# A change to a kernel

A Trainium2 kernel in Tile. Each change is traced through the code before it is run; then its result is given, and at the end why.

## The inputs

From the reference program:

~~~python
D_MODEL = 1024
BATCH = 1
SEQ = 512
DEPTH = 1
GRID_W = 64
CTX_LEN = 256
NA_HEAD_DIM = 64
N_NA_HEADS = (D_MODEL // 2) // NA_HEAD_DIM
NA_WIDTH = N_NA_HEADS * NA_HEAD_DIM
NA_WIN_H = 8
NA_WIN_W = 16
NA_QBLOCK_W = 16
NA_KSPAN_W = NA_QBLOCK_W + NA_WIN_W
ROPE_BASE = 10000.0
HG_DK = 128
HG_DV = 128
N_HG_HEADS = (D_MODEL // 2) // HG_DV
HG_KEY_WIDTH = N_HG_HEADS * HG_DK
HG_WIDTH = N_HG_HEADS * HG_DV
HG_CHUNK = 32
MIX_WIDTH = NA_WIDTH + HG_WIDTH
IN_COLS = 3 * NA_WIDTH + 3 * HG_KEY_WIDTH + 2 * HG_WIDTH
N_EXPERTS = 16
EC_CAPACITY_FACTOR = 2
D_EXPERT = ((8 * D_MODEL // 3 + 63) // 64) * 64
RMS_EPS = 1e-6
kernel_name = 'hybrid_na_hgrn2_ec_diffusion_block'
_drawn_inputs = setup_inputs
def setup_inputs(seed: int = 0) -> dict:
    key = jax.random.key(seed)
    ks = jax.random.split(key, 19)
    nrm = jax.random.normal
    d = D_MODEL
    f32 = jnp.float32
    return {
        'x': nrm(ks[0], (BATCH, SEQ, d), f32),
        'c': nrm(ks[1], (BATCH, d), f32),
        'ctx': nrm(ks[2], (BATCH, CTX_LEN, d), f32),
        'c_ctx': nrm(ks[3], (d,), f32),
        'w_mod': 0.5 * d ** -0.5 * nrm(ks[4], (DEPTH, d, 6 * d), f32),
        'b_mod': 0.01 * nrm(ks[5], (DEPTH, 6 * d), f32),
        'g_pre1': 1.0 + 0.05 * nrm(ks[6], (DEPTH, d), f32),
        'g_post1': 1.0 + 0.05 * nrm(ks[7], (DEPTH, d), f32),
        'g_pre2': 1.0 + 0.05 * nrm(ks[8], (DEPTH, d), f32),
        'g_post2': 1.0 + 0.05 * nrm(ks[9], (DEPTH, d), f32),
        'w_in': d ** -0.5 * nrm(ks[10], (DEPTH, d, IN_COLS), f32),
        'w_out': MIX_WIDTH ** -0.5 * nrm(ks[11], (DEPTH, MIX_WIDTH, d), f32),
        'na_rpb': 0.1 * nrm(ks[12], (DEPTH, N_NA_HEADS, 2 * NA_WIN_H - 1, 2 * NA_WIN_W - 1), f32),
        'hg_lb_logits': 0.5 * nrm(ks[13], (DEPTH + 1, HG_KEY_WIDTH), f32),
        'hg_norm': 1.0 + 0.05 * nrm(ks[14], (DEPTH, HG_DV), f32),
        'w_router': d ** -0.5 * nrm(ks[15], (DEPTH, d, N_EXPERTS), f32),
        'w_gate': d ** -0.5 * nrm(ks[16], (DEPTH, N_EXPERTS, d, D_EXPERT), f32),
        'w_up': d ** -0.5 * nrm(ks[17], (DEPTH, N_EXPERTS, d, D_EXPERT), f32),
        'w_down': D_EXPERT ** -0.5 * nrm(ks[18], (DEPTH, N_EXPERTS, D_EXPERT, d), f32),
    }
def setup_inputs(seed=0):
    import zlib
    import numpy as np
    out = dict(_drawn_inputs(seed))
    spreads = {}
    factors = {'g_post2': 3.807, 'na_rpb': 3.149}
    for name, (base, spread) in spreads.items():
        noise = np.random.default_rng([zlib.crc32(name.encode()), seed]).standard_normal(out[name].shape)
        drawn = base * np.exp(spread * noise) if base else spread * noise
        out[name] = jnp.asarray(drawn.astype(out[name].dtype))
    for name, factor in factors.items():
        out[name] = (out[name] * factor).astype(out[name].dtype)
    return out
~~~

## The kernel

This version passes the check below. Parts that the changes do not touch are left out, as marked.

~~~python
from contextlib import ExitStack
import numpy as np
import concourse.bass as bass
import concourse.tile as tile
from concourse import mybir
from concourse._compat import with_exitstack
F32 = mybir.dt.float32
F32R = mybir.dt.float32r
U32 = mybir.dt.uint32
I32 = mybir.dt.int32
AF = mybir.ActivationFunctionType
OP = mybir.AluOpType
PSUM = bass.MemoryType.PSUM
D = 1024
KT = D // 128
SEQ = 512
CTX = 256
NT = SEQ + CTX
GW = 64
NCB = 4
HG = 4
CH = 32
NE = 16
CAP = 64
DE = 2752
EPS = 1e-6
BIG = 1e30
COLS = {"qn": 0, "kn": 512, "vn": 1024, "qh": 1536, "zf": 2048, "zb": 2560, "ih": 3072, "gh": 3584}
C_ID = 0
C_IOTA = 128
C_RC = C_IOTA + 64
C_RS = C_RC + 512
C_WIN = C_RS + 512
C_MF = C_WIN + 96
C_MB = C_MF + 128
C_XF = C_MB + 128
C_XB = C_XF + 192
NCONST = C_XB + 192
N_SMALL = 48
# ... lines 40 to 46 left out
    pos = np.where((dd < 32)[:, None], (t // GW)[None, :], (t % GW)[None, :]).astype(np.float32)
# ... lines 48 to 52 left out
    for v, (j, c0) in enumerate(((0, 0), (1, 8), (3, 32))):
# ... lines 54 to 60 left out
    same = s // CH == k // CH
# ... lines 62 to 72 left out
def earlier():
    p = np.arange(128)
    r, q = (p // 16)[:, None], p[:, None]
    rt, qt = (p // 16)[None, :], p[None, :]
    m = [rt <= r] * 3 + [qt < q] + [rt < r] * 3
    return np.stack(m, axis=1).astype(np.float32)
def token_order():
    p = np.arange(128)
    return np.concatenate([(p // 16) * GW + 16 * j + p % 16 for j in range(4)])
@with_exitstack
def moe_block(ctx: ExitStack, tc: tile.TileContext, I, out, dbg=None):
    nc = tc.nc
    dbg = dbg or {}
    V, S, G, T = nc.vector, nc.scalar, nc.gpsimd, nc.tensor
    def pool(name, bufs=1, side=None, space=None):
        kw = {"reuse_waits": "tile"}
        if side:
            kw["side"] = side
        if space:
            kw["space"] = space
        cm = tc.tile_pool(name=name, bufs=bufs, **kw)
        return cm, cm.__enter__()
    def close(cm):
        cm.__exit__(None, None, None)
    dram = tc.dram_tile
    NSLOT = 18
    heap_cm, heap = pool("heap", side="left")
    def big(shape, name, dt=F32):
        return heap.tile(list(shape), dt, name=name, tag="h8", bufs=NSLOT)
    ps = ctx.enter_context(tc.tile_pool(name="ps", bufs=1, space=PSUM))
    def pst(shape, tag, bufs):
        return ps.tile(list(shape), F32, name=tag, tag=tag, bufs=bufs)
    def mmt(shape=(128, 512)):
        return pst(shape, "mm", 2)
    def aux(shape=(128, 512)):
        return pst(shape, "aux", 4)
    def otl(shape=(128, 512)):
        return pst(shape, "o", 2)
    side, side2 = [], []
    def tick(n=1, of=side):
        for _ in range(n):
            while of:
                try:
                    next(of[0])
                    break
                except StopIteration:
                    of.pop(0)
    def slot(n=3):
        tick(n)
        tick(1, side2)
    def drain():
        while side2:
            tick(1, side2)
        while side:
            tick()
    cst_cm, cst = pool("cst", side="left")
    cc = cst.tile([128, C_RC], F32, name="cc")
    small = cst.tile([128, N_SMALL], F32, name="small")
    nc.sync.dma_start(small, I["small"])
    nc.sync.dma_start(cc, I["consts"][:, 0:C_RC])
    ident = cc[:, C_ID:C_ID + 128]
    pm05 = cst.tile([128, 8], F32, name="pm05")
    G.memset(pm05, -0.5)
    sc32 = cst.tile([128, KT, 32], F32, name="sc32")
    G.memset(sc32, 0.0)
    zero1 = cst.tile([128, 1], F32, name="zero1")
    G.memset(zero1, 0.0)
    zero = zero1.to_broadcast([128, 256])
    one1 = cst.tile([128, 1], F32, name="one1")
    G.memset(one1, 1.0)
    one_r = one1.to_broadcast([128, 256])
    rows = big((128, 2, 2, 512), "rows")
    G.memset(rows, 0.0)
    onec = cst.tile([128, 2], F32, name="onec")
    G.memset(onec, 0.0)
    G.memset(onec[0:64, 1:2], 1.0)
    thirty = cst.tile([128, 2], F32, name="thirty")
    G.memset(thirty, D ** 0.5)
    G.memset(thirty[64:128, 0:1], 1.0)
    def rnorm_of(ss0, ss1, rs):
        V.tensor_scalar(rs, ss0, ss1, D * EPS, op0=OP.add, op1=OP.add)
        G.tensor_tensor(rs, rs, pm05[:, 0:1], op=OP.pow)
    def rstd_of(ss, rs, n, of=D):
        V.tensor_scalar(rs, ss, 1.0 / of, EPS, op0=OP.mult, op1=OP.add)
        G.tensor_tensor(rs, rs, pm05[:, 0:n], op=OP.pow)
    e_cm, ep = pool("early", side="right")
    xt = []
    def load_x(i):
        if i % 2 == 0:
            load_x.two = big((128, 2, D), f"x{i}")
        x = load_x.two[:, i % 2]
        src = I["x"][i * 128:(i + 1) * 128, :] if i < 4 else I["ctx"][(i - 4) * 128:(i - 3) * 128, :]
        nc.sync.dma_start(x, src)
        xt.append(x)
# ... lines 167 to 175 left out
    def load(u):
        if u < len(ulist):
            name, half = ulist[u]
            c0 = COLS[name] + 256 * half
            raws[u] = big((128, KT, 256), "wraw")
            nc.sync.dma_start(raws[u], I["w_in"][:, c0:c0 + 256].rearrange("(k p) c -> p k c", p=128))
    def split(u):
        if u < len(ulist):
            raw = raws.pop(u)
            hi = big((128, KT, 256), "whi", F32R)
            lo = big((128, KT, 256), "wlo", F32R)
            S.activation(hi, raw, AF.Copy)
            V.tensor_sub(lo, raw, hi.bitcast(F32))
            wparts[u] = hi, lo
    def begin(u):
        split(u + 1)
        load(u + 2)
        return wparts.pop(u)
    load(0)
    sgc = cst.tile([128, 16], F32, name="sgc")
# ... lines 196 to 198 left out
    ss = cst.tile([128, 6], F32, name="ss")
    rs = cst.tile([128, 6], F32, name="rs")
    junk = ep.tile([128, D], F32, name="junk")
    def norm_x(i):
        S.activation(junk, xt[i], AF.Square, accum_out=ss[:, i:i + 1])
        rstd_of(ss[:, i:i + 1], rs[:, i:i + 1], 1)
        V.tensor_scalar(xt[i], xt[i], rs[:, i:i + 1], None, op0=OP.mult)
    def load_half(b):
        wm = []
        for k in range(KT):
            if k % 2 == 0:
                wm2 = big((128, 2, 2, 512), "wm")
            wm.append(wm2[:, k % 2])
            nc.sync.dma_start(wm[k], I["w_mod"][k * 128:(k + 1) * 128, 0:2048].rearrange(
                "p (n c) -> p n c", n=2)[:, :, 512 * b:512 * b + 512])
        return wm
    def mod_half(pm, wm, k):
        for n in range(4):
            T.matmul(pm[32 * n:32 * n + 32, :], sc32[:, k, :], wm[k][:, n // 2, (n % 2) * 256:(n % 2) * 256 + 256],
                     start=(k == 0), stop=(k == KT - 1), tile_position=(0, 32 * n))
# ... lines 219 to 225 left out
    xT = [ep.tile([128, NT], F32, name=f"xT{k}") for k in range(KT)]
# ... lines 227 to 235 left out
    tab = big((128, NCONST - C_RC), "tab")
    nc.sync.dma_start(tab, I["consts"][:, C_RC:])
    def const(c, n):
        return tab[:, c - C_RC:c - C_RC + n]
    modT = cst.tile([128, 2, 16], F32, name="modT")
    hs = cst.tile([128, 2, 8], F32, name="hs")
    def mod_columns(b, pm):
        m1 = ep.tile([128, 256], F32, name=f"m1{b}")
# ... lines 244 to 248 left out
            def at(a):
                return a.rearrange("p (v b n q) -> p b v q n", v=2, b=2, n=2)[:, b]
# ... lines 251 to 255 left out
    hc = [big((128, 8, 256), f"hc{i}", F32R) for i in range(2)]
    def hT(i, k, t0, t1):
        if t0 < 512:
            return hl[i][k // 4][:, k % 4, t0:t1]
        return hc[i][:, k, t0 - 512:t1 - 512]
    def modulated(s, ks, t0, t1):
        for k in ks:
            x = xT[k][:, t0:t1]
            V.tensor_scalar(x, x, hs[:, s, k:k + 1], modT[:, s, k:k + 1], op0=OP.mult, op1=OP.add)
        for k in ks:
            x = xT[k][:, t0:t1]
            S.activation(hT(0, k, t0, t1), x, AF.Copy)
            V.tensor_sub(hT(1, k, t0, t1), x, hT(0, k, t0, t1).bitcast(F32))
    gate = big((128, 4, HG, 128), "gate")
    p2 = [[mmt((128, 2, 256)) for _ in range(2)], [aux((128, 2, 256)) for _ in range(2)]]
    def w2(u):
        return wparts[u]
    def gates(u, k):
        for n, (wx, hx) in enumerate(((0, 0), (1, 0), (0, 1))):
            for t in range(4):
                T.matmul(p2[u][t // 2][:, t % 2], hT(hx, k, t * 128, t * 128 + 128), w2(u)[wx][:, k, :],
                         start=(k == 0 and n == 0 and t % 2 == 0), stop=(k == KT - 1 and n == 2),
                         skip_group_check=True)
# ... lines 279 to 295 left out
        for t2 in range(2):
# ... lines 297 to 311 left out
    lb = cst.tile([128, HG], F32, name="lb")
    omlb = cst.tile([128, HG], F32, name="omlb")
    lt = cst.tile([128, 4, HG], F32, name="lt")
# ... lines 315 to 321 left out
    V.tensor_scalar(omlb, lb, -1.0, 1.0, op0=OP.mult, op1=OP.add)
    def feat(w, f, t0, t1):
        p = mmt((128, t1 - t0))
        a = slice(f * 128, f * 128 + 128)
        n = 0
        for k in range(KT):
            for wx, hx in ((0, 0), (0, 1), (1, 0)):
                T.matmul(p, w[wx][:, k, a], hT(hx, k, t0, t1), start=(n == 0), stop=(n == 3 * KT - 1))
                n += 1
        return p
    def toks(w, t0, p):
        n = 0
        for k in range(KT):
            for wx, hx in ((0, 0), (0, 1), (1, 0)):
                T.matmul(p, hT(hx, k, t0, t0 + 128), w[wx][:, k, :], start=(n == 0), stop=(n == 3 * KT - 1))
                n += 1
    for i in range(2):
        nc.sync.dma_start(rows[0:97:32, i], I["rows"][i])
    modd = dram([2, 4, 512], F32, name="modd")
    def mod_rest(rows):
        for b in range(2):
            part = big((128, 2048), "part")
# ... lines 344 to 363 left out
    hgn = gp.tile([128, 128], F32, name="hgn")
    nc.sync.dma_start(hgn, I["hg_norm"].to_broadcast([128, 128]))
    mixh = big((128, HG, 4, 128), "mixh")
    side2.append(mod_rest(rows))
    rows = None
    def t2k(name, shape=(128, 512)):
        return gp.tile(list(shape), F32, name=name, tag="t2k", bufs=6)
# ... lines 371 to 375 left out
    at = []
    for d in range(2):
        a = gp.tile([128, 4, 128], F32, name=f"at{d}")
# ... lines 379 to 382 left out
    rst = gp.tile([128, 512], F32, name="rst")
    G.memset(rst, 1.0)
    G.memset(rst[:, 0:512:CH], 0.0)
    def block_order(dst, src):
        return dst.rearrange("p j (r q) -> p r j q", q=16), src.rearrange("p (r j q) -> p r j q", r=8, j=4)
    def chunks(a):
        return a.rearrange("p (n c) -> p n c", c=CH)
    def hgrn_head(h, fks, q, v):
        X = {}
        for d in range(2):
            X[d] = {}
        for d in range(2):
            x, fk = X[d], fks[d]
            x["bb"] = bb = gp.tile([128, NT], F32, name="bb", bufs=2)
# ... lines 397 to 404 left out
        for d in range(2):
# ... lines 406 to 408 left out
            x["kd"] = kd = gp.tile([128, NT], F32, name="kd", bufs=2)
# ... lines 410 to 413 left out
        for d in range(2):
            x, fk = X[d], fks[d]
            ee, kd = x["ee"], x["kd"]
            x["qx"] = qx = gp.tile([128, 4, 224], F32, name="qx", bufs=2)
# ... lines 418 to 421 left out
            e = gp.tile([128, 4, 4], F32, name="e", bufs=2)
            pre = gp.tile([128, 4, 4], F32, name="pre", bufs=2)
            suf = gp.tile([128, 4, 4], F32, name="suf", bufs=2)
            x["dt"] = dt_ = gp.tile([128, 4], F32, name="dt", bufs=2)
# ... lines 426 to 479 left out
        for d in range(2):
# ... lines 481 to 487 left out
            x["kT"] = kT = gp.tile([128, 5, 128], F32, name="kT", bufs=1)
# ... lines 489 to 513 left out
        so = gp.tile([128, 4], F32, name="so", bufs=2)
        ro = gp.tile([128, 4], F32, name="ro", bufs=2)
# ... lines 516 to 526 left out
        dst, src = block_order(mixh[:, h], pY)
        V.tensor_copy(dst, src)
        yield
    def hgrn_pair(pr, fk, qs, vs):
        S.preload_act_table_set("natural_log_exp_and_others")
        for f in range(2):
            yield from hgrn_head(2 * pr + f, [fk[0][f], fk[1][f]], qs[f], vs[:, :, f * 128:(f + 1) * 128])
    for pr in range(2):
# ... lines 535 to 537 left out
        for f in range(2):
            q = gp.tile([128, 4, 128], F32, name="q", bufs=4)
# ... lines 540 to 546 left out
        for t2 in range(3):
# ... lines 548 to 553 left out
        for d in range(2):
            w = begin(u)
            u += 1
            for f in range(2):
                k_ = gp.tile([128, NT], F32, name="fk", bufs=4)
# ... lines 559 to 570 left out
    rc = const(C_RC, 512)
    rsn = const(C_RS, 512)
    swap = [(i + 16) % 32 for i in range(32)]
    def rope(src, tile2):
        t1 = tile2("rp1")
        t2 = tile2("rp2")
        V.stream_shuffle(t2, src, mask=swap)
        V.tensor_mul(t1, src, rc)
        G.tensor_mul(t2, t2, rsn)
        return t1, t2
    krot = big((128, 4, 512), "krot")
    kvc = big((128, 2, 4, 256), "kvc")
    kctx = kvc[:, 0]
# ... lines 584 to 601 left out
        for t2 in range(3):
# ... lines 603 to 617 left out
    close(g_cm)
    k_cm, keep = pool("keep", side="right")
    bef = keep.tile([128, 7, 128], F32, name="bef")
    nc.sync.dma_start(bef, I["bef"])
    before = [bef[:, 3 - j:7 - j].rearrange("p b c -> p (b c)") for j in range(4)]
    n_cm, np_ = pool("na", side="right")
    ve = big((128, 4, 512), "ve")
    vo = big((128, 3, 512), "vo")
# ... lines 626 to 628 left out
    def wout(k2):
        raw = big((128, 2, D), "woraw")
        nc.sync.dma_start(raw, I["w_out"][k2 * 256:(k2 + 1) * 256, :].rearrange("(k p) c -> p k c", p=128))
        hi = big((128, 2, D), "wohi", F32R)
        lo = big((128, 2, D), "wolo", F32R)
        S.activation(hi, raw, AF.Copy)
        V.tensor_sub(lo, raw, hi.bitcast(F32))
        return hi, lo
    def outproj(p, lhs, w, n):
        m = 0
        for wx, lx in ((0, 0), (1, 0), (0, 1)):
            for k in range(4):
                T.matmul(p, lhs[lx][:, k], w[k // 2][wx][:, k % 2, n * 512:(n + 1) * 512],
                         start=(m == 0), stop=(m == 11))
                m += 1
    qpl = big((128, 4, 4, 128), "qpl")
    qrot = big((128, 4, 4, 128), "qrot")
    def n2k(name):
        return np_.tile([128, 512], F32, name=name, tag="s", bufs=5)
    for half in range(2):
        w = begin(u)
        u += 1
        for f in range(2):
            hp = 2 * half + f
            p = feat(w, f, 0, 512)
            qs_ = n2k("qsc")
            S.activation(qs_, p, AF.Copy, scale=-0.125)
            t1, t2 = rope(qs_, n2k)
            dst, a1 = block_order(qrot[:, hp], t1)
            _, a2 = block_order(qrot[:, hp], t2)
            for j in range(4):
                G.tensor_add(dst[:, :, j], a1[:, :, j], a2[:, :, j])
            dst, a1 = block_order(qpl[:, hp], qs_)
            S.activation(dst, a1, AF.Copy)
    rpb = np_.tile([128, 8, 272], F32, name="rpb")
    nc.sync.dma_start(rpb, I["rpb"])
    wr = np_.tile([128, KT, NE], F32, name="wr")
    nc.sync.dma_start(wr, I["w_router"].rearrange("(k p) e -> p k e", p=128))
    mhi = big((128, HG, 4, 128), "mhi", F32R)
    mlo = big((128, HG, 4, 128), "mlo", F32R)
    S.activation(mhi, mixh, AF.Copy)
    V.tensor_sub(mlo, mixh, mhi.bitcast(F32))
    mixh = None
    res2 = [big((128, 2, D), f"res{i}") for i in range(2)]
    res = [res2[j // 2][:, j % 2] for j in range(4)]
    def out_state(mhi, mlo):
        wo = [wout(2), wout(3)]
        for j in range(4):
            for n in range(2):
                p = mmt()
                outproj(p, (mhi[:, :, j], mlo[:, :, j]), wo, n)
                S.activation(res[j][:, n * 512:(n + 1) * 512], p, AF.Copy)
                yield
    side.append(out_state(mhi, mlo))
    mhi = mlo = None
    affs = cst.tile([128, 4, NE], F32, name="affs")
    vt = [[ve[:, 0], ve[:, 1]], [vo[:, 0], vo[:, 1]], [vo[:, 1], vo[:, 2]], [ve[:, 2], ve[:, 3]]]
    pos = {}
    biases = [np_.tile([128, 512], F32, name=f"bias{i}") for i in range(2)]
    for b in biases:
        G.memset(b[:, 256:512], 0.0)
    def att_a(j, h):
        c0 = (0, 8, 24, 32)[j]
        off = (16, 8, 8, 0)[j]
        var = (0, 1, 1, 2)[j]
        win = const(C_WIN + 32 * var, 32)
        hp, pa = h // 2, slice(64 * (h % 2), 64 * (h % 2) + 64)
        bias = biases[h % 2]
        G.tensor_sub(bias[:, 0:256].rearrange("p (b r c) -> p r b c", b=4, r=8),
                     win[:, None, :].to_broadcast([128, 8, 32]).rearrange("p r (b c) -> p r b c", c=8),
                     rpb[:, h, off:off + 256].rearrange("p (r b c) -> p r b c", r=8, b=4))
        p = aux()
        kw = krot[pa, hp].rearrange("p (r b c) -> p b r c", r=8, b=8)[:, c0 // 8:c0 // 8 + 4]
        T.matmul(p[:, 0:256], qrot[pa, hp, j], kw, start=True, stop=True)
        T.matmul(p[:, 256:512], qpl[pa, hp, j], kctx[pa, hp], start=True, stop=True)
        s = n2k("s")
        mn = np_.tile([128, 4], F32, name="mn", bufs=4)
        V.tensor_tensor_reduce(out=s, in0=p, in1=bias, op0=OP.add, op1=OP.min, scale=1.0, scalar=3e38,
                               accum_out=mn[:, 1:2])
        S.activation(s, s, AF.Exp, scale=-1.0, bias=mn[:, 1:2], accum_out=mn[:, 2:3])
        return s, mn
    def att_n(s, mn):
        V.reciprocal(mn[:, 3:4], mn[:, 2:3])
        V.tensor_scalar(s, s, mn[:, 3:4], None, op0=OP.mult)
    def att_b(s):
        pT = aux((128, 4, 128))
        for i in range(4):
            T.transpose(pT[:, i], s[:, i * 128:(i + 1) * 128], ident)
        sT = np_.tile([128, 4, 128], F32, name="sT", bufs=3)
        S.activation(sT, pT, AF.Copy)
        return sT
    def att_c(j, h, sT):
        if h == 0:
            pos[j] = otl((128, 4, 128))
        hp, pa = h // 2, slice(64 * (h % 2), 64 * (h % 2) + 64)
        for i in range(4):
            vv = vt[j][i] if i < 2 else vc[:, i - 2]
            T.matmul(pos[j][pa, hp], vv[:, h * 64:(h + 1) * 64], sT[:, i], start=(i == 0), stop=(i == 3))
    wo_na = []
    gs = [big((128, 2, D), f"gs{i}") for i in range(2)]
    g1, sh2, s2 = gs[0][:, 0], gs[0][:, 1], gs[1][:, 0]
    def gain(t, v):
        src = modd.rearrange("b (v h) c -> (b v) (h c)", v=2)[v:v + 1]
        nc.sync.dma_start(t, src.to_broadcast([128, D]))
    for t, v in ((g1, 0), (sh2, 1), (s2, 2)):
        gain(t, v)
    cr = cst.tile([128, NE], F32, name="cr")
    shT = np_.tile([128, KT, 128], F32, name="hT2", bufs=1)
    def shift_logits():
        for k4 in range(2):
            pT = aux((128, 4, 128))
            for i in range(4):
                T.transpose(pT[:, i], sh2[:, (4 * k4 + i) * 128:(4 * k4 + i + 1) * 128], ident)
            V.tensor_copy(shT[:, 4 * k4:4 * k4 + 4], pT)
        yield
        pr_ = aux((128, NE))
        for k in range(KT):
            T.matmul(pr_, shT[:, k], wr[:, k], start=(k == 0), stop=(k == KT - 1))
        V.tensor_copy(cr, pr_)
        yield
# ... lines 749 to 751 left out
    def project(j, hp):
        if hp == 0:
            if not wo_na:
                wo_na.extend([wout(0), wout(1)])
            early[j] = ([np_.tile([128, 4, 128], F32R, name=nm, bufs=1) for nm in ("nhi", "nlo")], [mmt(), mmt()])
        (nhi, nlo), p = early[j]
        S.activation(nhi[:, hp], pos[j][:, hp], AF.Copy)
        V.tensor_sub(nlo[:, hp], pos[j][:, hp], nhi[:, hp].bitcast(F32))
        for n in range(2):
            for m, (wx, a) in enumerate(((0, nhi), (1, nhi), (0, nlo))):
                T.matmul(p[n], a[:, hp], wo_na[hp // 2][wx][:, hp % 2, n * 512:(n + 1) * 512],
                         start=(hp == 0 and m == 0), stop=(hp == 3 and m == 2))
    def finish(j):
        if j not in early:
            nhi = np_.tile([128, 4, 128], F32R, name="nhi", bufs=1)
            nlo = np_.tile([128, 4, 128], F32R, name="nlo", bufs=1)
            S.activation(nhi, pos[j], AF.Copy)
            V.tensor_sub(nlo, pos[j], nhi.bitcast(F32))
        xr = np_.tile([128, D], F32, name="xr", bufs=1)
        nc.gpsimd.dma_start(xr, I["xb"][j * 128:(j + 1) * 128, :])
# ... lines 772 to 774 left out
        m = np_.tile([128, D], F32, name="m", bufs=1)
        mg = np_.tile([128, D], F32, name="mg", bufs=1)
        sj = np_.tile([128, 8], F32, name="sj", bufs=2)
        junk = np_.tile([128, 512], F32, name="junk2", bufs=1)
        for n in range(2):
# ... lines 780 to 785 left out
            V.tensor_add(m[:, c], p, res[j][:, c])
            S.activation(junk, m[:, c], AF.Square, accum_out=sj[:, n:n + 1])
            V.tensor_mul(mg[:, c], m[:, c], g1[:, c])
            yield
        rnorm_of(sj[:, 0:1], sj[:, 1:2], sj[:, 2:3])
        yield
        x1 = res[j]
        xs2 = h2[j]
        for n in range(2):
            c = slice(n * 512, (n + 1) * 512)
            V.scalar_tensor_tensor(x1[:, c], mg[:, c], sj[:, 2:3], xr[:, c], op0=OP.mult, op1=OP.add)
            S.activation(junk, x1[:, c], AF.Square, accum_out=sj[:, 3 + n:4 + n])
            V.tensor_mul(xs2[:, c], x1[:, c], s2[:, c])
            if n:
# ... lines 800 to 803 left out
        hT2 = np_.tile([128, KT, 128], F32, name="hT2", bufs=1)
        for k4 in range(2):
# ... lines 806 to 810 left out
        pr_ = aux((128, NE))
        for k in range(KT):
            T.matmul(pr_, hT2[:, k], wr[:, k], start=(k == 0), stop=(k == KT - 1))
        sm = np_.tile([128, 4], F32, name="sm", bufs=2)
        V.scalar_tensor_tensor(affs[:, j], pr_, sj[:, 5:6], cr, op0=OP.mult, op1=OP.add)
        V.tensor_reduce(sm[:, 1:2], affs[:, j], axis=mybir.AxisListType.X, op=OP.max, negate=True)
        S.activation(affs[:, j], affs[:, j], AF.Exp, bias=sm[:, 1:2], accum_out=sm[:, 2:3])
# ... lines 818 to 820 left out
        for n in range(2):
            c = slice(n * 512, (n + 1) * 512)
            V.scalar_tensor_tensor(xs2[:, c], xs2[:, c], sj[:, 5:6], sh2[:, c], op0=OP.mult, op1=OP.add)
        if "h2" in dbg:
            nc.gpsimd.dma_start(dbg["h2"][j * 128:(j + 1) * 128], xs2)
    side.append(shift_logits())
    def ranks(e, row, rk, rows, c0, c1, part):
        n = c1 - c0
        for j in rows:
            a = affs[:, j, e:e + 1]
            junk = keep.tile([128, 512], F32, name="cmp", bufs=1)
            V.tensor_scalar(junk[:, 0:n], row[:, c0:c1], a, 0.0, op0=OP.is_gt, op1=OP.add,
                            accum_out=rk[:, j, part:part + 1])
            V.scalar_tensor_tensor(junk[:, 0:n], row[:, c0:c1], a, before[j][:, c0:c1], op0=OP.is_equal, op1=OP.mult,
                                   accum_out=rk[:, j, part + 1:part + 2])
    def spread(e, row, j0, j1):
        pr_ = aux((128, (j1 - j0) * 128))
        for j in range(j0, j1):
            T.transpose(pr_[:, (j - j0) * 128:(j - j0 + 1) * 128], affs[:, j, e:e + 1].to_broadcast([128, 128]), ident)
        S.activation(row[:, j0 * 128:j1 * 128], pr_, AF.Copy)
    first = {}
    def ranks_first(part):
        if part == 0:
            first["row"] = keep.tile([128, 512], F32, name="row", bufs=1)
            first["rk"] = keep.tile([128, 4, 4], F32, name="rk4")
            G.memset(first["rk"], 0.0)
            spread(0, first["row"], 0, 3)
        else:
            ranks(0, first["row"], first["rk"], range(3), 0, 384, 0)
        yield
    units = [(j, h) for j in range(4) for h in range(8)]
    A, B = {}, {}
    LB, LC = 3, 4
    for n in range(len(units) + LC):
        if n < len(units):
            A[n] = att_a(*units[n])
        if 0 <= n - 1 < len(units):
            att_n(*A[n - 1])
        if 0 <= n - LB < len(units):
            B[n - LB] = att_b(A.pop(n - LB)[0])
        if n - LC >= 0:
            j, h = units[n - LC]
            att_c(j, h, B.pop(n - LC))
            if j in [3] and h in (5, 7):
                for hp in range(0 if h == 5 else h // 2, h // 2 + 1):
                    project(j, hp)
            if h == 7:
                side.append(finish(j))
                if j > 1:
                    side.append(ranks_first(j - 2))
        tick()
    drain()
    if "aff" in dbg:
        nc.gpsimd.dma_start(dbg["aff"].rearrange("(t p) e -> p t e", p=128), affs)
    close(n_cm)
    tab = None
    g1 = sh2 = s2 = gs = None
    ctx.enter_context(tc.manual_schedule())
    m_cm, mp = pool("moe", side="right")
    acc = []
    iota = cc[:, C_IOTA:C_IOTA + CAP]
    def one_hot(hot, rk, i):
        rt = mp.tile([128, 4], F32, name="rt", bufs=2)
        V.tensor_reduce(rt, rk, axis=mybir.AxisListType.X, op=OP.add)
        V.tensor_tensor(hot[:, :, i], iota[:, None, :].to_broadcast([128, 4, CAP]),
                        rt[:, :, None].to_broadcast([128, 4, CAP]), op=OP.is_equal)
    def select(e0, out):
        hot = mp.tile([128, 4, 2, CAP], F32, name="hot", bufs=2)
        xT = mp.tile([128, KT, 2, CAP], F32, name="xT", bufs=2)
        back = mp.tile([128, 512], F32R, name="back", bufs=2)
        gt = mp.tile([128, 2], F32, name="gt", bufs=2)
        out.append((xT, back, gt))
        def gather():
            for k4 in range(2):
                pX = aux((128, 4, 2, CAP))
                for k in range(4):
                    for j in range(4):
                        T.matmul(pX[:, k], h2[j][:, (4 * k4 + k) * 128:(4 * k4 + k + 1) * 128], hot[:, j],
                                 start=(j == 0), stop=(j == 3))
                S.activation(xT[:, 4 * k4:4 * k4 + 4], pX, AF.Copy)
                yield
        def gather_one(i):
            pG = aux()
            for j in range(4):
                for g in range(2):
                    T.matmul(pG[64 * g:64 * g + 64], hot[:, j, i], h2[j][:, g * 512:(g + 1) * 512],
                             start=(j == 0), stop=(j == 3))
            xg = keep.tile([128, 512], F32, name="cmp", bufs=1)
            S.activation(xg, pG, AF.Copy)
            pX = aux((128, 4, 2, CAP))
            for k in range(4):
                T.transpose(pX[:, k].rearrange("p g c -> p (g c)"), xg[:, k * 128:(k + 1) * 128], ident)
            V.tensor_copy(xT[:, 0:4, i], pX[:, :, 0])
            S.activation(xT[:, 4:8, i], pX[:, :, 1], AF.Copy)
        for i in range(2):
            e = e0 + i
            if e == 0:
                row, rk = first["row"], first["rk"]
                spread(e, row, 3, 4)
                ranks(e, row, rk, range(3), 384, 512, 2)
                ranks(e, row, rk, [3], 0, 512, 0)
            else:
                row = keep.tile([128, 512], F32, name="row", bufs=1)
                rk = mp.tile([128, 4, 2], F32, name="rk", bufs=2)
                spread(e, row, 0, 4)
                ranks(e, row, rk, range(4), 0, 512, 0)
            one_hot(hot, rk, i)
            yield
            if e0 == 0:
                gather_one(i)
# ... lines 931 to 941 left out
        if e0 + 2 == NE:
            hot2 = mp.tile([128, 4, 2, CAP], F32, name="hot", bufs=2)
            for i in range(2):
                G.tensor_copy(hot2[:, :, i], hot[:, :, 1])
            back2 = mp.tile([128, 512], F32R, name="back2")
            gt2 = mp.tile([128, 1], F32, name="gt2")
# ... lines 948 to 958 left out
    def expert(e, xT, y, i):
        xe = [xT[:, k, i] for k in range(KT)]
        hid = mp.tile([128, 22, CAP], F32, name="hidT", bufs=1)
        def turn(c, n, sl):
            f0 = c // 128
            pT = aux((128, 4, CAP))
            for f in range((n + 127) // 128):
                m = min(128, n - f * 128)
                T.transpose(pT[0:m, f], sl[:, f * 128:f * 128 + m], ident[0:64, 0:64])
            nf = n // 128
            V.tensor_copy(hid[:, f0:f0 + nf], pT[:, 0:nf])
            if n % 128:
                V.tensor_copy(hid[0:n % 128, f0 + nf], pT[0:n % 128, nf])
        late = None
        for c, n in cuts:
            ws = []
            for nm in ("w_gate", "w_up"):
                src = I[nm][e].rearrange("(k p) f -> p k f", p=128)
                t = []
                for k4 in range(2):
                    if (c, nm, k4) in ((1536, "w_up", 0), (1536, "w_up", 1), (2048, "w_gate", 0)):
                        w = mp.tile([128, 4, 512], F32, name="wx", bufs=3)
# ... lines 981 to 992 left out
            sl = mp.tile([64, 512], F32, name="sl", bufs=2)
            S.activation(sl[:, 0:n], p[0:64, 0:n], AF.Silu)
            V.tensor_mul(sl[:, 0:n], sl[:, 0:n], p[64:128, 0:n])
            late = c, n, sl
            tick()
        src = I["w_down"][e]
# ... lines 999 to 1019 left out
        for g in range(2):
            S.activation(y[i * CAP:(i + 1) * CAP, g * 512:(g + 1) * 512], pd[64 * g:64 * g + 64], AF.Copy)
    def down_last(src, hid, late, turn):
        for n in range(2):
            pd = otl()
# ... lines 1025 to 1038 left out
            yield pd
    def parts(dst, src, gate_):
        S.activation(dst[0], src, AF.Copy, scale=gate_)
        V.scalar_tensor_tensor(dst[1], src, gate_, dst[0].bitcast(F32), op0=OP.mult, op1=OP.subtract)
    def add_rows(j, n, back, yn):
        p = mmt()
        for i in range(2):
            T.matmul(p, back[:, j * 128:(j + 1) * 128], yn[i], start=(i == 0), stop=(i == 1))
        return acc[j][:, n * 512:(n + 1) * 512], p
    def scatter(e0, back, gt, y, r=slice(0, 2 * CAP)):
        if not acc:
            acc2 = [big((128, 2, D), f"acc{i}") for i in range(2)]
# ... lines 1051 to 1068 left out
    for _ in range(2):
        next(s0)
    side.append(s0)
    for e0 in range(0, NE, 2):
        xT, back, gt = sel.pop(0)
        y = big((128, D), "y")
        for _ in expert(e0, xT, y, 0):
# ... lines 1076 to 1084 left out
    xT2, back2, gt2 = sel.pop(0)
    g2 = big((128, 2, D), "g2")[:, 0]
    gain(g2, 3)
    sums = mp.tile([128, 4, 4], F32, name="sums")
# ... lines 1089 to 1091 left out
    for n, pd in enumerate(expert(NE - 1, xT, None, 1)):
# ... lines 1093 to 1096 left out
        def total(j, n):
            a, p = add_rows(j, n, back2, [yl[:, 0, n], yl[:, 1, n]])
            V.tensor_add(a, a, p)
            S.activation(o[j][:, n * 512:(n + 1) * 512], a, AF.Square, accum_out=sums[:, j, n:n + 1])
            if n:
                rnorm_of(sums[:, j, 0:1], sums[:, j, 1:2], sums[:, j, 2:3])
            c = slice(n * 512, (n + 1) * 512)
            G.tensor_mul(a, a, g2[:, c])
        def first():
            for j in range(4):
                total(j, 0)
                yield
        if n == 0:
            side.append(first())
    def close_block(j):
        for n in range(2):
            c = slice(n * 512, (n + 1) * 512)
            V.scalar_tensor_tensor(o[j][:, c], acc[j][:, c], sums[:, j, 2:3], res[j][:, c], op0=OP.mult, op1=OP.add)
        nc.sync.dma_start(out[j * 128:(j + 1) * 128], o[j])
# ... lines 1116 to 1123 left out
    close(heap_cm)
def layout(x, c, ctx, c_ctx, w_mod, b_mod, g_pre1, g_post1, g_pre2, g_post2, w_in, w_out, na_rpb,
           hg_lb_logits, hg_norm, w_router, w_gate, w_up, w_down):
    x, ctx = np.asarray(x), np.asarray(ctx)
# ... lines 1128 to 1134 left out
    rows = np.stack([bm, gm]).transpose(0, 2, 1, 3)
# ... lines 1136 to 1146 left out
def kernel(**inputs):
# ... lines 1148 to 1151 left out
    for name, a in layout(**inputs).items():
        a = np.ascontiguousarray(a)
        arrays[f"in_{name}_dram"] = a
        aps[name] = nc.dram_tensor(f"in_{name}_dram", a.shape, mybir.dt.from_np(a.dtype), kind="ExternalInput").ap()
    out = nc.dram_tensor("out_0_dram", (SEQ, D), F32, kind="ExternalOutput").ap()
# ... lines 1157 to 1160 left out
    full = np.empty_like(got)
    full[token_order()] = got
    return full.reshape(1, SEQ, D)
~~~

## The check

Each version is built for the chip and then run in the instruction-level simulator with its race detector on. The run must end, and the outputs must be finite and agree with the reference within bounds. A version can fail by a data race, a semaphore race, a deadlock, NaN or inf, wrong values, a read of memory that it has not written, or a refusal by the build. The simulator fills memory that was never written with NaN and refuses most reads of bytes that still belong to an earlier tile. Tile gives a tile its slot at its first write; tiles of one tag take their slots in the order in which the code first writes them, while other ready work may be reordered; a deadlock over slots is found when the kernel is built.

## Change 1, to the kernel above

~~~diff
--- before.py
+++ after.py
@@ -6,6 +6,7 @@
 from concourse._compat import with_exitstack
 F32 = mybir.dt.float32
 F32R = mybir.dt.float32r
+BF16 = mybir.dt.bfloat16
 U32 = mybir.dt.uint32
 I32 = mybir.dt.int32
 AF = mybir.ActivationFunctionType
@@ -28,10 +29,10 @@
 COLS = {"qn": 0, "kn": 512, "vn": 1024, "qh": 1536, "zf": 2048, "zb": 2560, "ih": 3072, "gh": 3584}
 C_ID = 0
 C_IOTA = 128
-C_RC = C_IOTA + 64
+C_WIN = C_IOTA + 64
+C_RC = C_WIN + 96
 C_RS = C_RC + 512
-C_WIN = C_RS + 512
-C_MF = C_WIN + 96
+C_MF = C_RS + 512
 C_MB = C_MF + 128
 C_XF = C_MB + 128
 C_XB = C_XF + 192
@@ -617,8 +618,8 @@
     gate = None
     close(g_cm)
     k_cm, keep = pool("keep", side="right")
-    bef = keep.tile([128, 7, 128], F32, name="bef")
-    nc.sync.dma_start(bef, I["bef"])
+    bef = keep.tile([128, 7, 128], BF16, name="bef")
+    nc.gpsimd.dma_start(bef, I["bef"])
     before = [bef[:, 3 - j:7 - j].rearrange("p b c -> p (b c)") for j in range(4)]
     n_cm, np_ = pool("na", side="right")
     ve = big((128, 4, 512), "ve")
@@ -631,8 +632,10 @@
         nc.sync.dma_start(raw, I["w_out"][k2 * 256:(k2 + 1) * 256, :].rearrange("(k p) c -> p k c", p=128))
         hi = big((128, 2, D), "wohi", F32R)
         lo = big((128, 2, D), "wolo", F32R)
-        S.activation(hi, raw, AF.Copy)
-        V.tensor_sub(lo, raw, hi.bitcast(F32))
+        for i in range(8):
+            k, c = i // 4, slice(256 * (i % 4), 256 * (i % 4) + 256)
+            S.activation(hi[:, k, c], raw[:, k, c], AF.Copy)
+            V.tensor_sub(lo[:, k, c], raw[:, k, c], hi[:, k, c].bitcast(F32))
         return hi, lo
     def outproj(p, lhs, w, n):
         m = 0
@@ -641,10 +644,9 @@
                 T.matmul(p, lhs[lx][:, k], w[k // 2][wx][:, k % 2, n * 512:(n + 1) * 512],
                          start=(m == 0), stop=(m == 11))
                 m += 1
-    qpl = big((128, 4, 4, 128), "qpl")
-    qrot = big((128, 4, 4, 128), "qrot")
+    qb = [big((128, 4, 2, 2, 128), f"qb{i}") for i in range(2)]
     def n2k(name):
-        return np_.tile([128, 512], F32, name=name, tag="s", bufs=5)
+        return np_.tile([128, 512], F32, name=name, tag="s", bufs=4)
     for half in range(2):
         w = begin(u)
         u += 1
@@ -654,20 +656,23 @@
             qs_ = n2k("qsc")
             S.activation(qs_, p, AF.Copy, scale=-0.125)
             t1, t2 = rope(qs_, n2k)
-            dst, a1 = block_order(qrot[:, hp], t1)
-            _, a2 = block_order(qrot[:, hp], t2)
+            a1, a2, a3 = (a.rearrange("p (r j q) -> p r j q", r=8, j=4) for a in (t1, t2, qs_))
             for j in range(4):
-                G.tensor_add(dst[:, :, j], a1[:, :, j], a2[:, :, j])
-            dst, a1 = block_order(qpl[:, hp], qs_)
-            S.activation(dst, a1, AF.Copy)
+                dst = qb[j // 2][:, hp, 0, j % 2].rearrange("p (r q) -> p r q", q=16)
+                G.tensor_add(dst, a1[:, :, j], a2[:, :, j])
+            for i in range(2):
+                dst = qb[i][:, hp, 1].rearrange("p j (r q) -> p r j q", q=16)
+                S.activation(dst, a3[:, :, 2 * i:2 * i + 2], AF.Copy)
+    tab = rc = rsn = None
     rpb = np_.tile([128, 8, 272], F32, name="rpb")
     nc.sync.dma_start(rpb, I["rpb"])
     wr = np_.tile([128, KT, NE], F32, name="wr")
     nc.sync.dma_start(wr, I["w_router"].rearrange("(k p) e -> p k e", p=128))
     mhi = big((128, HG, 4, 128), "mhi", F32R)
     mlo = big((128, HG, 4, 128), "mlo", F32R)
-    S.activation(mhi, mixh, AF.Copy)
-    V.tensor_sub(mlo, mixh, mhi.bitcast(F32))
+    for h in range(HG):
+        S.activation(mhi[:, h], mixh[:, h], AF.Copy)
+        V.tensor_sub(mlo[:, h], mixh[:, h], mhi[:, h].bitcast(F32))
     mixh = None
     res2 = [big((128, 2, D), f"res{i}") for i in range(2)]
     res = [res2[j // 2][:, j % 2] for j in range(4)]
@@ -691,7 +696,7 @@
         c0 = (0, 8, 24, 32)[j]
         off = (16, 8, 8, 0)[j]
         var = (0, 1, 1, 2)[j]
-        win = const(C_WIN + 32 * var, 32)
+        win = cc[:, C_WIN + 32 * var:C_WIN + 32 * var + 32]
         hp, pa = h // 2, slice(64 * (h % 2), 64 * (h % 2) + 64)
         bias = biases[h % 2]
         G.tensor_sub(bias[:, 0:256].rearrange("p (b r c) -> p r b c", b=4, r=8),
@@ -699,8 +704,8 @@
                      rpb[:, h, off:off + 256].rearrange("p (r b c) -> p r b c", r=8, b=4))
         p = aux()
         kw = krot[pa, hp].rearrange("p (r b c) -> p b r c", r=8, b=8)[:, c0 // 8:c0 // 8 + 4]
-        T.matmul(p[:, 0:256], qrot[pa, hp, j], kw, start=True, stop=True)
-        T.matmul(p[:, 256:512], qpl[pa, hp, j], kctx[pa, hp], start=True, stop=True)
+        T.matmul(p[:, 0:256], qb[j // 2][pa, hp, 0, j % 2], kw, start=True, stop=True)
+        T.matmul(p[:, 256:512], qb[j // 2][pa, hp, 1, j % 2], kctx[pa, hp], start=True, stop=True)
         s = n2k("s")
         mn = np_.tile([128, 4], F32, name="mn", bufs=4)
         V.tensor_tensor_reduce(out=s, in0=p, in1=bias, op0=OP.add, op1=OP.min, scale=1.0, scalar=3e38,
@@ -714,16 +719,17 @@
         pT = aux((128, 4, 128))
         for i in range(4):
             T.transpose(pT[:, i], s[:, i * 128:(i + 1) * 128], ident)
-        sT = np_.tile([128, 4, 128], F32, name="sT", bufs=3)
+        sT = np_.tile([128, 4, 128], F32, name="sT", bufs=4)
         S.activation(sT, pT, AF.Copy)
         return sT
-    def att_c(j, h, sT):
-        if h == 0:
+    def att_c(j, hp, sT):
+        if hp == 0:
             pos[j] = otl((128, 4, 128))
-        hp, pa = h // 2, slice(64 * (h % 2), 64 * (h % 2) + 64)
         for i in range(4):
             vv = vt[j][i] if i < 2 else vc[:, i - 2]
-            T.matmul(pos[j][pa, hp], vv[:, h * 64:(h + 1) * 64], sT[:, i], start=(i == 0), stop=(i == 3))
+            for g in range(2):
+                T.matmul(pos[j][64 * g:64 * g + 64, hp], vv[:, hp * 128 + g * 64:hp * 128 + g * 64 + 64], sT[g][:, i],
+                         start=(i == 0), stop=(i == 3))
     wo_na = []
     gs = [big((128, 2, D), f"gs{i}") for i in range(2)]
     g1, sh2, s2 = gs[0][:, 0], gs[0][:, 1], gs[1][:, 0]
@@ -767,13 +773,18 @@
             nlo = np_.tile([128, 4, 128], F32R, name="nlo", bufs=1)
             S.activation(nhi, pos[j], AF.Copy)
             V.tensor_sub(nlo, pos[j], nhi.bitcast(F32))
-        xr = np_.tile([128, D], F32, name="xr", bufs=1)
-        nc.gpsimd.dma_start(xr, I["xb"][j * 128:(j + 1) * 128, :])
+        src = I["xb"][j * 128:(j + 1) * 128, :]
+        if j < 3:
+            nc.gpsimd.dma_start(gs[1][:, 1], src)
+            xr = [gs[1][:, 1, n * 512:(n + 1) * 512] for n in range(2)]
+        else:
+            xr = [n2k("xr") for _ in range(2)]
+            for n in range(2):
+                nc.gpsimd.dma_start(xr[n], src[:, n * 512:(n + 1) * 512])
         if not wo_na:
             wo_na.extend([wout(0), wout(1)])
         yield
-        m = np_.tile([128, D], F32, name="m", bufs=1)
-        mg = np_.tile([128, D], F32, name="mg", bufs=1)
+        mg = m = res[j]
         sj = np_.tile([128, 8], F32, name="sj", bufs=2)
         junk = np_.tile([128, 512], F32, name="junk2", bufs=1)
         for n in range(2):
@@ -785,15 +796,17 @@
                 outproj(p, (nhi, nlo), wo_na, n)
             V.tensor_add(m[:, c], p, res[j][:, c])
             S.activation(junk, m[:, c], AF.Square, accum_out=sj[:, n:n + 1])
+            yield
+        for n in range(2):
+            c = slice(n * 512, (n + 1) * 512)
             V.tensor_mul(mg[:, c], m[:, c], g1[:, c])
-            yield
         rnorm_of(sj[:, 0:1], sj[:, 1:2], sj[:, 2:3])
         yield
         x1 = res[j]
         xs2 = h2[j]
         for n in range(2):
             c = slice(n * 512, (n + 1) * 512)
-            V.scalar_tensor_tensor(x1[:, c], mg[:, c], sj[:, 2:3], xr[:, c], op0=OP.mult, op1=OP.add)
+            V.scalar_tensor_tensor(x1[:, c], mg[:, c], sj[:, 2:3], xr[n], op0=OP.mult, op1=OP.add)
             S.activation(junk, x1[:, c], AF.Square, accum_out=sj[:, 3 + n:4 + n])
             V.tensor_mul(xs2[:, c], x1[:, c], s2[:, c])
             if n:
@@ -811,6 +824,12 @@
         pr_ = aux((128, NE))
         for k in range(KT):
             T.matmul(pr_, hT2[:, k], wr[:, k], start=(k == 0), stop=(k == KT - 1))
+        if j == 3:
+            yield
+        for n in range(2):
+            c = slice(n * 512, (n + 1) * 512)
+            S.activation(xs2[:, c], xs2[:, c], AF.Copy, scale=sj[:, 5:6])
+            G.tensor_add(xs2[:, c], xs2[:, c], sh2[:, c])
         sm = np_.tile([128, 4], F32, name="sm", bufs=2)
         V.scalar_tensor_tensor(affs[:, j], pr_, sj[:, 5:6], cr, op0=OP.mult, op1=OP.add)
         V.tensor_reduce(sm[:, 1:2], affs[:, j], axis=mybir.AxisListType.X, op=OP.max, negate=True)
@@ -818,75 +837,82 @@
         V.reciprocal(sm[:, 3:4], sm[:, 2:3])
         V.tensor_scalar(affs[:, j], affs[:, j], sm[:, 3:4], None, op0=OP.mult)
         yield
-        for n in range(2):
-            c = slice(n * 512, (n + 1) * 512)
-            V.scalar_tensor_tensor(xs2[:, c], xs2[:, c], sj[:, 5:6], sh2[:, c], op0=OP.mult, op1=OP.add)
         if "h2" in dbg:
             nc.gpsimd.dma_start(dbg["h2"][j * 128:(j + 1) * 128], xs2)
-    side.append(shift_logits())
+    side.insert(0, shift_logits())
     def ranks(e, row, rk, rows, c0, c1, part):
         n = c1 - c0
-        for j in rows:
+        full = keep.tile([128, 512], BF16, name="cmp", bufs=1)
+        for i, j in enumerate(rows):
             a = affs[:, j, e:e + 1]
-            junk = keep.tile([128, 512], F32, name="cmp", bufs=1)
-            V.tensor_scalar(junk[:, 0:n], row[:, c0:c1], a, 0.0, op0=OP.is_gt, op1=OP.add,
+            q = 256 * (i % 2) if n == 128 else 0
+            junk = full[:, q:q + n]
+            V.tensor_scalar(junk, row[:, c0:c1], a, 0.0, op0=OP.is_gt, op1=OP.add,
                             accum_out=rk[:, j, part:part + 1])
-            V.scalar_tensor_tensor(junk[:, 0:n], row[:, c0:c1], a, before[j][:, c0:c1], op0=OP.is_equal, op1=OP.mult,
+            junk = full[:, q + 128:q + 256] if n == 128 else junk
+            V.scalar_tensor_tensor(junk, row[:, c0:c1], a, before[j][:, c0:c1], op0=OP.is_equal, op1=OP.mult,
                                    accum_out=rk[:, j, part + 1:part + 2])
     def spread(e, row, j0, j1):
-        pr_ = aux((128, (j1 - j0) * 128))
         for j in range(j0, j1):
-            T.transpose(pr_[:, (j - j0) * 128:(j - j0 + 1) * 128], affs[:, j, e:e + 1].to_broadcast([128, 128]), ident)
-        S.activation(row[:, j0 * 128:j1 * 128], pr_, AF.Copy)
+            T.transpose(row[:, j * 128:(j + 1) * 128], affs[:, j, e:e + 1].to_broadcast([128, 128]), ident)
     first = {}
     def ranks_first(part):
         if part == 0:
-            first["row"] = keep.tile([128, 512], F32, name="row", bufs=1)
+            first["row"] = otl()
             first["rk"] = keep.tile([128, 4, 4], F32, name="rk4")
-            G.memset(first["rk"], 0.0)
             spread(0, first["row"], 0, 3)
         else:
             ranks(0, first["row"], first["rk"], range(3), 0, 384, 0)
         yield
     units = [(j, h) for j in range(4) for h in range(8)]
     A, B = {}, {}
-    LB, LC = 3, 4
+    LB, LC = 4, 5
     for n in range(len(units) + LC):
         if n < len(units):
             A[n] = att_a(*units[n])
-        if 0 <= n - 1 < len(units):
-            att_n(*A[n - 1])
+        if 0 <= n - 2 < len(units):
+            att_n(*A[n - 2])
         if 0 <= n - LB < len(units):
             B[n - LB] = att_b(A.pop(n - LB)[0])
-        if n - LC >= 0:
+        if n - LC >= 0 and (n - LC) % 2:
             j, h = units[n - LC]
-            att_c(j, h, B.pop(n - LC))
-            if j in [3] and h in (5, 7):
-                for hp in range(0 if h == 5 else h // 2, h // 2 + 1):
-                    project(j, hp)
-            if h == 7:
+            hp = h // 2
+            att_c(j, hp, [B.pop(n - LC - 1), B.pop(n - LC)])
+            if j in [3] and hp > 1:
+                for i in range(0 if hp == 2 else hp, hp + 1):
+                    project(j, i)
+            if hp == 3 and j < 3:
                 side.append(finish(j))
-                if j > 1:
-                    side.append(ranks_first(j - 2))
+                if j == 2:
+                    side += [ranks_first(0), ranks_first(1)]
         tick()
+    ctx.enter_context(tc.manual_schedule())
+    end = finish(3)
+    for c in "eeteeteetteee":
+        if c == "e":
+            next(end, None)
+        else:
+            tick()
     drain()
+    for _ in end:
+        pass
     if "aff" in dbg:
         nc.gpsimd.dma_start(dbg["aff"].rearrange("(t p) e -> p t e", p=128), affs)
     close(n_cm)
-    tab = None
     g1 = sh2 = s2 = gs = None
-    ctx.enter_context(tc.manual_schedule())
     m_cm, mp = pool("moe", side="right")
     acc = []
     iota = cc[:, C_IOTA:C_IOTA + CAP]
-    def one_hot(hot, rk, i):
+    def one_hot(hot, rk, i, j0=0, j1=4):
+        n = j1 - j0
         rt = mp.tile([128, 4], F32, name="rt", bufs=2)
-        V.tensor_reduce(rt, rk, axis=mybir.AxisListType.X, op=OP.add)
-        V.tensor_tensor(hot[:, :, i], iota[:, None, :].to_broadcast([128, 4, CAP]),
-                        rt[:, :, None].to_broadcast([128, 4, CAP]), op=OP.is_equal)
+        V.tensor_reduce(rt[:, 0:n], rk[:, j0:j1], axis=mybir.AxisListType.X, op=OP.add)
+        V.tensor_tensor(hot[:, j0:j1, i], iota[:, None, :].to_broadcast([128, n, CAP]),
+                        rt[:, 0:n, None].to_broadcast([128, n, CAP]), op=OP.is_equal)
     def select(e0, out):
-        hot = mp.tile([128, 4, 2, CAP], F32, name="hot", bufs=2)
-        xT = mp.tile([128, KT, 2, CAP], F32, name="xT", bufs=2)
+        room = big((128, 1536), "room") if e0 else mp.tile([128, 1536], F32, name="room")
+        hot = room[:, 0:512].rearrange("p (j i c) -> p j i c", j=4, i=2)
+        xT = room[:, 512:1536].rearrange("p (k i c) -> p k i c", k=KT, i=2)
         back = mp.tile([128, 512], F32R, name="back", bufs=2)
         gt = mp.tile([128, 2], F32, name="gt", bufs=2)
         out.append((xT, back, gt))
@@ -905,7 +931,7 @@
                 for g in range(2):
                     T.matmul(pG[64 * g:64 * g + 64], hot[:, j, i], h2[j][:, g * 512:(g + 1) * 512],
                              start=(j == 0), stop=(j == 3))
-            xg = keep.tile([128, 512], F32, name="cmp", bufs=1)
+            xg = big((128, 512), "xg") if i else mp.tile([128, 512], F32, name="sl", bufs=1)
             S.activation(xg, pG, AF.Copy)
             pX = aux((128, 4, 2, CAP))
             for k in range(4):
@@ -917,16 +943,21 @@
             if e == 0:
                 row, rk = first["row"], first["rk"]
                 spread(e, row, 3, 4)
+                ranks(e, row, rk, [3], 0, 384, 0)
                 ranks(e, row, rk, range(3), 384, 512, 2)
-                ranks(e, row, rk, [3], 0, 512, 0)
+                one_hot(hot, rk, i, 0, 3)
+                ranks(e, row, rk, [3], 384, 512, 2)
+                one_hot(hot, rk, i, 3, 4)
             else:
-                row = keep.tile([128, 512], F32, name="row", bufs=1)
+                row = aux()
                 rk = mp.tile([128, 4, 2], F32, name="rk", bufs=2)
                 spread(e, row, 0, 4)
                 ranks(e, row, rk, range(4), 0, 512, 0)
-            one_hot(hot, rk, i)
+                one_hot(hot, rk, i)
             yield
             if e0 == 0:
+                for _ in range(2 * i):
+                    yield
                 gather_one(i)
                 yield
         if e0:
@@ -940,10 +971,10 @@
             T.transpose(pT[:, j * 128:(j + 1) * 128], hot[:, j].rearrange("p i c -> p (i c)"), ident)
         S.activation(back, pT, AF.Copy)
         if e0 + 2 == NE:
-            hot2 = mp.tile([128, 4, 2, CAP], F32, name="hot", bufs=2)
+            hot2 = big((128, 4, 2, CAP), "hot2")
             for i in range(2):
                 G.tensor_copy(hot2[:, :, i], hot[:, :, 1])
-            back2 = mp.tile([128, 512], F32R, name="back2")
+            back2 = big((128, 512), "back2", F32R)
             gt2 = mp.tile([128, 1], F32, name="gt2")
             out.append((xT, back2, gt2))
             yield
@@ -975,8 +1006,14 @@
             for nm in ("w_gate", "w_up"):
                 src = I[nm][e].rearrange("(k p) f -> p k f", p=128)
                 t = []
-                for k4 in range(2):
-                    if (c, nm, k4) in ((1536, "w_up", 0), (1536, "w_up", 1), (2048, "w_gate", 0)):
+                if n < 256:
+                    w = big((128, KT, n), nm) if e else keep.tile([128, KT, n], F32, name="wk", bufs=2)
+                    nc.sync.dma_start(w, src[:, :, c:c + n])
+                    t = [w[:, 0:4], w[:, 4:8]]
+                for k4 in range(2 if n >= 256 else 0):
+                    if c == 0 and nm == "w_gate" and e != 1:
+                        w = keep.tile([128, 4, 512], F32, name="wk", bufs=2)
+                    elif (c, nm, k4) in ((1536, "w_up", 0), (1536, "w_up", 1), (2048, "w_gate", 0)):
                         w = mp.tile([128, 4, 512], F32, name="wx", bufs=3)
                     else:
                         w = big((128, 4, 512), nm)
@@ -990,7 +1027,7 @@
                              start=(k == 0), stop=(k == KT - 1))
             if late:
                 turn(*late)
-            sl = mp.tile([64, 512], F32, name="sl", bufs=2)
+            sl = mp.tile([128, 512], F32, name="sl", bufs=1)[0:64]
             S.activation(sl[:, 0:n], p[0:64, 0:n], AF.Silu)
             V.tensor_mul(sl[:, 0:n], sl[:, 0:n], p[64:128, 0:n])
             late = c, n, sl
~~~

### Trace

1. The diff in order.
 - `BF16` is added.
 - The win columns move into `cc`. `C_WIN`=192, `C_RC`=288, `C_RS`=800 and `C_MF`=1312, so `tab` shrinks by 96 columns.
 - `bef` becomes BF16, loaded by a casting GpSimd DMA.
 - `wout` and `mhi`/`mlo` are made in slices.
 - `qpl`/`qrot` become two `qb` tiles. Tag "s" goes from 5 to 4 bufs, and `tab` is dropped earlier.
 - `sT` gets 4 bufs, and `att_c` works per head pair.
 - In `finish`, `xr` lives in `gs[1][:, 1]` or in "s" tiles, `m` and `mg` alias `res[j]`, and the h2 scaling moves to ScalarE and GpSimd.
 - `shift_logits` goes to the front of `side`.
 - `ranks` writes BF16 junk, `row` moves to PSUM, and the memset of `rk4` goes.
 - LB and LC become 4 and 5, and manual scheduling begins before `finish(3)`.
 - `hot`/`xT` become `room`. `xg`, `hot2`, `back2` and "wk" change pools, and "sl" goes to one buffer.

2. Constants: who writes the win columns? `cc` is `[128, 288]`, loaded from `consts[:, 0:C_RC]`, so 192..287 are inside it. The remainder, `C_RC:`, feeds `tab`, and `const` subtracts `C_RC`. The widths agree: 1664 columns. Part of the host table builder is left out; only its use of these names can be assumed. After `tab = rc = rsn = None` the only printed reader was `win`, now in `cc`; the last `rope` call is above it.

3. `bef` cast: the Trainium skill's DMA page allows casts only from GpSimd, and the line is `nc.gpsimd.dma_start(bef, ...)`. Values are 0 and 1, exact in BF16. Legal.

4. `qb` indices. For j=3: `qb[1][:, hp, 0, 1]` is written from `a1[:, :, 3]`, and `att_a` reads `qb[1][pa, hp, 0, 1]`. Plain half: i=1 writes j index 0..1 from `a3[:, :, 2:4]`. Each is 128 columns as (r q), 8 by 16. These match the old block order.

5. Does "s" with 4 bufs deadlock? At n=4, `s_4` needs the slot of `s_0`, whose reader `att_b(0)` is later in the same trip. This loop is still under the free scheduler. `att_b(0)` needs `s_0` normalised (`att_n(0)` at n=2) and an aux slot. In aux order come p_3, p_4, pT_0. Of four slots, p_0..p_2 are already consumed, since s_0..s_2 had slots. The transposes do not depend on `s_4`, so they run and release it. A middle trip has p_{n-1}, pT_{n-5}, p_n, pT_{n-4}: four. No cycle. In the q loop three tiles per f are used, and every reader is traced before the next f.

6. `sT` and `att_c`. At n=6, n-LC=1, which pops B[0] and B[1] while B[2] is live: three of four. Last trip n=36 handles unit 31, pair 30 and 31, so nothing remains. Columns `hp * 128 + g * 64` equal the old `h * 64`. The two g chains interleave in one bank, each with start at i=0. The Trainium skill's PSUM page clears bits per bank and written quadrants; g=0 owns quadrants 0 and 1, g=1 owns 2 and 3, so neither start clears the other. Both chains use full rows, so they differ in column tile only.

7. `project` at hp=2 (n=34) handles 0..2 and at hp=3 handles 3, after both halves are written. `finish(3)` is now the generator `end`, fully consumed by `for _ in end`.

8. Aliasing in `finish`: `V.tensor_add(m, p, res)` is in place, `Square` reads m, then `mg = m*g1` is in place after both halves, then `x1 = mg*r + xr`. Each keeps its operand at the same index; Tile tracks the ScalarE read before the overwrite. `gs[1][:, 1]` had no other owner (g1, sh2 and s2 hold the other three). Its reload for j=1 waits on j=0's reads through tracking. For j=3 two "s" tiles hold `xr`; all score tiles have had their readers by then.

9. h2: is the scaling early for its readers? It stands after the `pr_` matmuls, so the `hT2` transposes precede it in code. ScalarE multiplies by `sj[:, 5:6]`, then GpSimd adds `sh2`, all in SBUF. The result equals the old expression. `shift_logits` gives `cr` and releases the "hT2" slot before `finish(0)` starts at n=12.

10. Manual order: can `end` and the side list lock over tags with one slot, such as "hT2"? `finish(2)` starts its ticks at n=28 if nothing is queued ahead, with nine ticks before the manual part. Its yields are partly left out; nine are suggested by the visible structure, which would finish it. The "eeteeteetteee" order cannot be checked further.

11. `row` in PSUM: "o" order is pos0..pos3, row. Row takes the slot of `pos[2]`, whose reads in `finish(2)` come first in `side`. Pos3 holds the other. The down projections need "o" only after `select` has read row. `spread` transposes do not accumulate, so clearing bits is harmless. In `ranks`, row is the sole PSUM tensor input; `before` is SBUF. GpSimd never touches row.

12. `rk4` without memset: who writes all 16 columns? j=0..2 parts 0,1 by `ranks_first(1)`, parts 2,3 by the 384..512 call. j=3: parts 0,1 from 0..384 and 2,3 from 384..512. `one_hot` 0..3 comes after the first set, 3..4 after the second. Every column is written. Junk slices: for n=128, i=0,1,2 give q=0,256,0, inside 512. The accumulators stay F32.

13. "sl" with one buffer under manual order: `turn(*late)` is traced before the next `sl` tile, so its reader precedes. `gather_one(0)` uses it in the second `next(s0)`, before expert 0. `gather_one(1)` runs about four ticks into expert 0, ahead of expert 1, and takes a heap tile.

14. "wk": expert 0 uses both at c=0 and again at c=2560 (n=192); other experts except 1 use it at c=0. Matmuls of the earlier use come first. `KT * 192` = 1536 floats fits 8 KiB. `room` is 1536 floats also; `hot` 512 and `xT` 1024 fill it.

15. Space in the expert phase, bytes: heap 18*8192=147456. cst about 3296. keep 1792+1024+64+16384=19264. moe: room 6144, back 4096, hid 5632, wx 24576, sl 2048 and small tiles about 288, so 42784. Total 212800 against about 208 KiB. It fits by very little, with part of the tiles left out. In the attention phase: 170016 plus about 40200, which fits more loosely.

16. Heap slots in the expert phase: h2 2, res 2, acc 2, y and rooms about 4, leaving near 8 for weights. Near the end `hot2`, `back2` and `g2` add three. No cycle appears.

17. Weighing: no fault was followed to a failure. The riskiest new access is the unmemset `rk4` read by `one_hot`, closed by `ranks(e, row, rk, [3], 384, 512, 2)` before the second `one_hot`. Residual doubts are the narrow margin and the manual interleave of `finish`. The forecast is that the version passes.

Verdict before the run: it passes the check (chance of passing: 77 in 100).

### Result

The version passed the check.

## Why change 1 passed

A near version deadlocked:

~~~text
DeadlockException: Deadlock detected!
Tile sl_4619 (needed by I-4620, InstActivation from kernel.py::935) is waiting for a slot of tag 'sl' (without tag= or offset=, a tile's tag is its name) of pool 'moe' (bufs=1); all of that tag's slots are held by sl_4607.
If the tiles on a line above must be live at the same time, raise bufs= for their tag or give some of them another tag.
  line 1194, in kernel: with tile.TileContext(nc) as tc:
~~~

From that version to this one:

~~~diff
--- before.py
+++ after.py
@@ -932,5 +932,5 @@
                     T.matmul(pG[64 * g:64 * g + 64], hot[:, j, i], h2[j][:, g * 512:(g + 1) * 512],
                              start=(j == 0), stop=(j == 3))
-            xg = mp.tile([128, 512], F32, name="sl", bufs=1)
+            xg = big((128, 512), "xg") if i else mp.tile([128, 512], F32, name="sl", bufs=1)
             S.activation(xg, pG, AF.Copy)
             pX = aux((128, 4, 2, CAP))
~~~

The riskiest place is tag "sl" of pool "moe", cut to `bufs=1` under `tc.manual_schedule()`. In `expert`, each cut writes `sl`, sets `late = c, n, sl` and calls `tick()`. Its transposes are traced only by `turn(*late)` afterwards. So during `tick()` the only slot is held, and its reader comes later in the fixed order.

Two `next(s0)` calls come before `side.append(s0)`. The second runs `gather_one(0)`, while no expert tile exists, so its `xg` may share "sl". Then `for _ in range(2 * i)` adds two yields for i=1, so `gather_one(1)` falls on the fourth later step of `s0`, within expert 0's ticks by the printed structure.

The near version gave that `xg` the same tag. Its message says `sl_4619`, needed by an `InstActivation`, waits while `sl_4607` holds all slots. Counted from the hunk header, line 935 of the near version is `S.activation(xg, pG, AF.Copy)`. The first gather runs before any expert tile and its transposes are traced at once, so the waiting tile is the second gather's `xg` and the holder is an expert `sl` still owed its `turn`. `big((128, 512), "xg") if i` sends the second gather to the heap's "h8" slots and removes that wait.

The rule comes from the message, with the order from the code: under a manual schedule, a one-slot tag must not be requested before its holder's last reader is traced, if that reader stands behind work that needs the new tile. The build found the near deadlock, so no program reached a chip.

The trace in hindsight. The forecast was right. Step 13 decided it: `turn(*late)` precedes the next `sl`, `gather_one(0)` runs before expert 0, and `gather_one(1)` "takes a heap tile". It did not say that `tick()` runs while `sl` is held, which is why the heap tile matters. Step 17 ranked the unmemset `rk4` as riskiest instead.

The byte sums recount to 212800, a narrow margin.

The pass settles the build's space and slot doubts and the manual interleave of `finish`. Steps 10, 14, 15 and 16 leaned on left-out yields, cuts, tiles or slot counts.

To carry over. When a tag is cut to one slot under a manual schedule, list every tile of that tag, those written by generators stepped from `tick()` included, and check that none is first written between a holder's write and its deferred last reader.
